# A change to a kernel

A Trainium2 kernel in Tile for eight cores. Each change is traced through the code before it is run; then its result is given, and at the end why.

## The inputs

From the reference program:

~~~python
D_MODEL = 1024
BATCH = 1
SEQ = 256
DEPTH = 2
MIX_WIDTH = D_MODEL
CONV_WIDTH = MIX_WIDTH // 2
CONV_GROUPS = 4
CONV_WIN = 31
DN_WIDTH = MIX_WIDTH - CONV_WIDTH
DN_HEADS = 4
DN_HEAD_DIM = DN_WIDTH // DN_HEADS
SHORT_CONV = 4
CHUNK = 64
D_FF_DENSE = 2816
N_EXPERTS = 8
TOP_K = 2
D_FF_EXPERT = 3584
N_DENSE = (DEPTH + 1) // 2
N_MOE = DEPTH // 2
DEEPNORM_ALPHA = (2 * DEPTH) ** 0.25
DEEPNORM_BETA = (8 * DEPTH) ** -0.25
LN_EPS = 1e-5
RMS_EPS = 1e-6
L2_EPS = 1e-6
IN_SIZES = (CONV_WIDTH, CONV_WIDTH, DN_WIDTH, DN_WIDTH, DN_WIDTH, DN_WIDTH, DN_HEADS, DN_HEADS)
IN_COLS = sum(IN_SIZES)
IN_SPLITS = tuple(int(s) for s in np.cumsum(IN_SIZES)[:-1])
kernel_name = "hybrid_conformer_deltanet_deepnorm_moe"
_drawn_inputs = setup_float32
def setup_float32(seed: int = 0) -> dict:
    key = jax.random.key(0)
    ks = jax.random.split(key, 24)
    f32 = jnp.float32
    nrm = lambda k, shape, scale: jax.random.normal(k, shape, f32) * scale
    dt = jnp.exp(jax.random.uniform(ks[8], (DEPTH, DN_HEADS), f32, np.log(1e-3), np.log(1e-1)))
    return {
        "x": nrm(ks[0], (BATCH, SEQ, D_MODEL), 1.0),
        "w_in": nrm(ks[1], (DEPTH, D_MODEL, IN_COLS), D_MODEL ** -0.5),
        "conv_dw_w": nrm(ks[2], (DEPTH, CONV_WIN, CONV_WIDTH), CONV_WIN ** -0.5),
        "conv_dw_b": nrm(ks[3], (DEPTH, CONV_WIDTH), 0.02),
        "conv_ln_g": 1.0 + nrm(ks[4], (DEPTH, CONV_WIDTH), 0.02),
        "conv_ln_b": nrm(ks[5], (DEPTH, CONV_WIDTH), 0.02),
        "short_conv_w": nrm(ks[6], (DEPTH, SHORT_CONV, 3 * DN_WIDTH), SHORT_CONV ** -0.5),
        "a_log": jnp.log(jax.random.uniform(ks[7], (DEPTH, DN_HEADS), f32, 1.0, 16.0)),
        "dt_bias": dt + jnp.log(-jnp.expm1(-dt)),
        "out_norm_g": 1.0 + nrm(ks[9], (DEPTH, DN_HEAD_DIM), 0.02),
        "w_out": nrm(ks[10], (DEPTH, MIX_WIDTH, D_MODEL), MIX_WIDTH ** -0.5 * DEEPNORM_BETA),
        "ln_mix_g": 1.0 + nrm(ks[11], (DEPTH, D_MODEL), 0.02),
        "ln_mix_b": nrm(ks[12], (DEPTH, D_MODEL), 0.02),
        "ffn_w_gate": nrm(ks[13], (N_DENSE, D_MODEL, D_FF_DENSE), D_MODEL ** -0.5),
        "ffn_w_up": nrm(ks[14], (N_DENSE, D_MODEL, D_FF_DENSE), D_MODEL ** -0.5),
        "ffn_w_down": nrm(ks[15], (N_DENSE, D_FF_DENSE, D_MODEL), D_FF_DENSE ** -0.5 * DEEPNORM_BETA),
        "router_w": nrm(ks[16], (N_MOE, D_MODEL, N_EXPERTS), D_MODEL ** -0.5),
        "moe_w_gate": nrm(ks[17], (N_MOE, N_EXPERTS, D_MODEL, D_FF_EXPERT), D_MODEL ** -0.5),
        "moe_w_up": nrm(ks[18], (N_MOE, N_EXPERTS, D_MODEL, D_FF_EXPERT), D_MODEL ** -0.5),
        "moe_w_down": nrm(ks[19], (N_MOE, N_EXPERTS, D_FF_EXPERT, D_MODEL), D_FF_EXPERT ** -0.5 * DEEPNORM_BETA),
        "ln_ffn_g": 1.0 + nrm(ks[20], (DEPTH, D_MODEL), 0.02),
        "ln_ffn_b": nrm(ks[21], (DEPTH, D_MODEL), 0.02),
    }
def setup_float32(seed=0):
    import zlib
    import numpy as np
    out = dict(_drawn_inputs(seed))
    spreads = {}
    factors = {'conv_dw_b': 4.045, 'conv_ln_g': 5.105, 'conv_ln_b': 5.693, 'out_norm_g': 8.0}
    for name, (base, spread) in spreads.items():
        noise = np.random.default_rng([zlib.crc32(name.encode()), seed]).standard_normal(out[name].shape)
        drawn = base * np.exp(spread * noise) if base else spread * noise
        out[name] = __import__('jax').numpy.asarray(drawn.astype(out[name].dtype))
    for name, factor in factors.items():
        out[name] = (out[name] * factor).astype(out[name].dtype)
    return out
def setup_inputs():
    return {k: jnp.asarray(v).astype(jnp.bfloat16) for k, v in setup_float32(0).items()}
~~~

## The kernel

This version passes the check below. Parts that the changes do not touch are left out, as marked.

~~~python
import ml_dtypes
import numpy as np
from concourse import bass, mybir
F32 = mybir.dt.float32
BF16 = mybir.dt.bfloat16
I32 = mybir.dt.int32
U32 = mybir.dt.uint32
AF = mybir.ActivationFunctionType
OP = mybir.AluOpType
AX = mybir.AxisListType
G8 = [list(range(8))]
ALL = ("core_a", "core_b", "hbm")
ALPHA = float(4 ** 0.25)
LN_EPS = 1e-5
RMS_EPS = 1e-6
L2_EPS = 1e-6
NSLOT = 8
def input_shard_spec():
    return {
        "conv_dw_w": (None, None, ALL),
        "conv_dw_b": (None, ALL),
        "out_norm_g": (None, "hbm"),
# ... lines 23 to 31 left out
def _consts():
    p = np.arange(128)
    i, j = np.meshgrid(p, p)
    f = {}
    f["ident"] = (i == j)
    f["triu"] = (j <= i)
    f["iota8"] = np.broadcast_to(np.arange(8)[None, :], (128, 8))
    g = {}
    g["ident"] = (i == j)
    g["e64"] = (np.arange(64)[None, :] == (p % 64)[:, None])
    lo = j > i
# ... lines 43 to 49 left out
    g["m128L"] = lo & (i // 32 != j // 32)
    res = []
    for h in (f, g):
        offs, o = {}, 0
        for n in h:
            offs[n] = (o, h[n].shape[1])
            o += h[n].shape[1]
        res += [np.ascontiguousarray(np.concatenate([h[n].astype(np.float32) for n in h], axis=1)), offs]
    return res
def kernel(tc, ins, outs):
    nc = tc.nc
    V, S, PE, PL, SY = nc.vector, nc.scalar, nc.tensor, nc.gpsimd, nc.sync
# ... lines 62 to 65 left out
    cdram = nc.inline_tensor(carr, name="kconsts")
    bdram = nc.inline_tensor(barr.astype(ml_dtypes.bfloat16), name="kbconsts")
    with tc.sbuf_pool(name="cst", bufs=1) as cp, tc.sbuf_pool(name="wts", bufs=1) as wp, \
            tc.sbuf_pool(name="act", bufs=1) as ap_, tc.psum_pool(name="ps", bufs=6) as pp, \
            tc.psum_pool(name="py", bufs=1) as py:
        def mm(o, l, r, start=True, stop=True):
            return PE.matmul(o, l, r, start=start, stop=stop)
        def psum(shape, dt=F32):
            return pp.tile(shape, dt, name="mmp", tag="mmp")
        SHARED = {"xtok": ("b4", 2), "rf": ("b4", 2), "xa": ("b4", 2), "lvf": ("b4", 2),
                  "th": ("t2", 1), "xr": ("t2", 1), "yb": ("gb", 1), "xg": ("b4", 2),
                  "sg": ("t1", 2), "cvv": ("t1", 2), "tv": ("t1", 2), "bar": ("t1", 2),
                  "mt": ("ft", 2), "hT": ("hp", 1), "P": ("E8", 1), "Pg": ("ML", 1), "PgT": ("sq", 1),
                  "ct": ("t1", 2), "cn": ("z", 1)}
        def sb(shape, dt, name, bufs=1):
            tag, bufs = SHARED.get(name, (name, bufs))
            return ap_.tile(shape, dt, name=name, tag=tag, bufs=bufs)
        def bc(a, shape):
            return a.to_broadcast(shape)
        order = mybir.DependencyInfo(mybir.DependencyClass.NoSync, mybir.DependencyReason.DATA)
        acts = {"set": None, "since": []}
        def act(**kw):
            i_ = S.activation(**kw)
            if acts["set"] is not None:
                tc.add_manual_dep(i_.ins, acts["set"].ins.name, order, reason="table set")
            acts["since"].append(i_)
            return i_
        def tables(name):
            i_ = S.preload_act_table_set(name)
            for k in acts["since"]:
                tc.add_manual_dep(i_.ins, k.ins.name, order, reason="table set")
            if acts["set"] is not None:
                tc.add_manual_dep(i_.ins, acts["set"].ins.name, order, reason="table set")
            acts["set"], acts["since"] = i_, []
        tables("natural_log_exp_and_others")
        epsc = cp.tile([128, 4], F32, name="epsc")
# ... lines 102 to 104 left out
        def rsqrt(o, i, eps):
            act(out=o, in_=i, func=AF.Ln, bias=eps)
            act(out=o, in_=o, func=AF.Exp, scale=-0.5)
        def gate_div(o, e, num):
            V.tensor_scalar(out=e, in0=e, scalar1=1.0, scalar2=None, op0=OP.add)
            V.reciprocal(out=e, in_=e)
            V.tensor_tensor(out=o, in0=num, in1=e, op=OP.mult)
        xtok = sb([128, 2, 1024], BF16, "xtok")
        SY.dma_start(out=xtok[:], in_=ins["x"][0].rearrange("(j p) d -> p j d", p=128))
        cb = cp.tile([128, barr.shape[1]], BF16, name="cb")
        cf = cp.tile([128, carr.shape[1]], F32, name="cf")
        def C(n):
            o, w = coff[n]
            return cf[:, o:o + w]
        def CB(n):
            o, w = boff[n]
            return cb[:, o:o + w]
        ident, e64 = CB("ident"), CB("e64")
        def gated(inst, after):
            if after is not None:
                tc.add_manual_dep(inst.ins, after.ins.name,
                                  mybir.DependencyInfo(mybir.DependencyClass.Sync, mybir.DependencyReason.DATA),
                                  reason="load order")
        def load(o, i, after=None, eng=None):
            gated((eng or SY).dma_start(out=o, in_=i), after)
        def load_win(l, after=None, w=None):
            first = w is None
            if first:
                w = wp.tile([128, 8, 520], BF16, name="win", tag="win", bufs=1)
            W = ins["w_in"][l].rearrange("(k p) c -> p k c", p=128)
# ... lines 135 to 145 left out
        def load_wout(l, after=None):
            w = wp.tile([128, 8, 1024], BF16, name="wout", tag="wout", bufs=1)
            W = ins["w_out"][l]
            load(w[0:64], W[0:512, :].rearrange("(r p) d -> p r d", p=64), after)
            load(w[64:128], W[512:1024, :].rearrange("(r p) d -> p r d", p=64), after)
            return w
# ... lines 152 to 158 left out
        SCW = ins["short_conv_w"].rearrange("l j c -> (l j) c")
        w0 = wp.tile([128, 8, 520], BF16, name="win", tag="win", bufs=1)
# ... lines 161 to 185 left out
        def slot(extra=0):
            if extra == 1:
                x1 = wp.tile([128, 8, 520], BF16, name="win", tag="win", bufs=1)
                x2 = wp.tile([128, 8, 1024], BF16, name="wout", tag="wout", bufs=1)
                x1, x2 = x1[:].rearrange("p a b -> p (a b)"), x2[:].rearrange("p a b -> p (a b)")
                extras.append([x2[:, k * 2048:(k + 1) * 2048] for k in range(1, 4)])
                return x1[:, 0:2048], x1[:, 2048:4096], x2[:, 0:2048]
            if extra == 2:
                return tuple(extras[0])
            return tuple(wp.tile([128, 2048], BF16, name=n, tag=n, bufs=NSLOT) for n in ("mg", "mu", "md"))
        extras = []
        s1, s2 = slot(), slot()
        FG = ins["ffn_w_gate"][0].rearrange("(k p) c -> p k c", p=128)
        FU = ins["ffn_w_up"][0].rearrange("(k p) c -> p k c", p=128)
# ... lines 200 to 205 left out
        def load_ffn(after):
            load(fda, ins["ffn_w_down"][0, 0:256].rearrange("(k p) d -> p k d", p=128), after)
            load(fdb, ins["ffn_w_down"][0, 256:352], after)
        rw = wp.tile([128, 8, 8], BF16, name="rw")
# ... lines 210 to 213 left out
        moe_w, tiles, unit = [], [], [0]
        def preload(n, after=None):
            for _ in range(n):
                gidx, kind = divmod(unit[0], 3)
                unit[0] += 1
                e, i = divmod(gidx, 7)
                if kind == 0:
                    t = slot(max(0, gidx - 7) if gidx < 10 else 0)
                    moe_w.append((t[0][:].rearrange("p (k c) -> p k c", k=8), t[1][:].rearrange("p (k c) -> p k c", k=8), t[2][:].rearrange("p (k d) -> p k d", k=2)))
                src = (Wg[e, :, :, i * 256:(i + 1) * 256], Wu[e, :, :, i * 256:(i + 1) * 256], Wd[e, :, 2 * i:2 * i + 2, :])[kind]
                load(moe_w[gidx][kind], src, after)
        zer4 = cp.tile([128, 512], BF16, name="zer4")
        V.memset(zer4[:], 0.0)
        zer = zer4[:, 0:128]
        onesd = cp.tile([128, 128], BF16, name="onesd")
        V.memset(onesd[:], 1.0 / 1024)
        ones1 = cp.tile([128, 128], BF16, name="ones1")
        V.memset(ones1[:], 1.0)
        ones5 = cp.tile([128, 64], BF16, name="ones5")
        V.memset(ones5[0:64, :], 1.0 / 512)
        V.memset(ones5[64:128, :], 1.0 / 128)
        onesf = cp.tile([128, 128], F32, name="onesf")
        PL.memset(onesf[:], 1.0)
        rwf = cp.tile([128, 8, 8], F32, name="rwf")
        pcol = cp.tile([128, 154], F32, name="pcol")
        acol = cp.tile([128, 4], F32, name="acol")
        dqs, dcs = [], []
        def prep_small():
            psa = psum([128, 58], BF16)
            PE.transpose(psa[:], stA[:], ident[0:58, 0:58])
            V.tensor_copy(out=pcol[:, 0:58], in_=psa[:])
            pal = psum([128, 4])
            mm(pal[:], ones1[0:1, :], alr[:])
            act(out=acol[:, 0:2], in_=pal[:, 0:2], func=AF.Exp)
            V.tensor_copy(out=acol[:, 2:4], in_=pal[:, 2:4])
        def prep_small2():
            psb = psum([128, 96], BF16)
            PE.transpose(psb[:], stB[:], ident[0:96, 0:96])
            V.tensor_copy(out=pcol[:, 58:154], in_=psb[:])
        def prep(l):
            dq = wp.tile([128, 3, 4, 128], BF16, name="dq%d" % l)
            def diag(E, k):
                E.tensor_tensor(out=dq[:, k], in0=ident.unsqueeze(1).to_broadcast([128, 4, 128]),
                                in1=pcol[:, 34 + 8 * k + 4 * l:38 + 8 * k + 4 * l].unsqueeze(2).to_broadcast([128, 4, 128]), op=OP.mult)
            diag(V if l == 0 else PL, 1)
            dc = wp.tile([128, 16, 64], BF16, name="dc%d" % l)
            PL.tensor_tensor(out=dc[:], in0=e64.unsqueeze(1).to_broadcast([128, 16, 64]),
                             in1=pcol[:, 16 * l:16 * l + 16].unsqueeze(2).to_broadcast([128, 16, 64]), op=OP.mult)
            diag(PL, 0)
            PL.tensor_tensor(out=dq[0:64, 2, :, 0:64], in0=ident[0:64, 0:64].unsqueeze(1).to_broadcast([64, 4, 64]),
                             in1=pcol[0:64, 50 + 4 * l:54 + 4 * l].unsqueeze(2).to_broadcast([64, 4, 64]), op=OP.mult)
            dqs.append(dq)
            dcs.append(dc)
        def lnp(l, k):
            o = 58 + 32 + 16 * k + 8 * l
            return pcol[:, o:o + 8]
        def follow(i_, after):
            if after is not None:
                tc.add_manual_dep(i_.ins, after.ins.name, order, reason="order")
            return i_
        def warm(n, after):
            if n == 0:
                return
            pz = psum([128, 512])
            for _ in range(n):
                i_ = mm(pz[:], zer, zer4[:])
                if after is not None:
                    tc.add_manual_dep(i_.ins, after.ins.name, order, reason="clock")
        def exchange(dst, src, **kw):
            with tc.collective(replica_groups=G8, shared_outs=[dst], sems=1) as cc:
                (recv,) = cc.sems
                inc = cc.remote_dma_broadcast_einops(dst, src, remote_sem=recv, **kw)
                cc.wait_inc(recv, inc, acquire=[dst])
        lnlast = [None]
        def layernorm(pm, xres, g, b, nwarm):
            B3 = [128, 8, 32]
            z = sb(B3, F32, "z")
            zz = sb([128, 8, 2, 32], BF16, "zz")
            V.scalar_tensor_tensor(out=z[:], in0=xres[:], scalar=ALPHA, in1=pm, op0=OP.mult, op1=OP.add)
            act(out=zz[:, :, 1, :], in_=z[:], func=AF.Square)
            V.tensor_copy(out=zz[:, :, 0, :], in_=z[:])
            pst = psum([128, 2, 32])
            for c in range(8):
                i_ = mm(pst[:], onesd[:], zz[:, c], start=c == 0, stop=c == 7)
            warm(nwarm, i_)
            st = sb([128, 2, 32], F32, "st")
            V.tensor_copy(out=st[:], in_=pst[:])
            v = sb([128, 32], F32, "lnv")
            V.tensor_tensor(out=v[:], in0=st[:, 0], in1=st[:, 0], op=OP.mult)
            V.tensor_tensor(out=v[:], in0=st[:, 1], in1=v[:], op=OP.subtract)
            i_ = V.tensor_scalar(out=v[:], in0=v[:], scalar1=0.0, scalar2=None, op0=OP.max)
            rsqrt(v[:], v[:], LNE)
            follow(V.tensor_tensor(out=z[:], in0=z[:], in1=st[:, 0].unsqueeze(1).to_broadcast(B3), op=OP.subtract), i_)
            V.tensor_tensor(out=z[:], in0=z[:], in1=g.unsqueeze(2).to_broadcast(B3), op=OP.mult)
            xb = sb(B3, BF16, "xb", bufs=2)
            xo = sb(B3, F32, "xo", bufs=2)
            H3 = [128, 4, 32]
            for h in range(2):
                hs = slice(4 * h, 4 * h + 4)
                V.tensor_tensor(out=z[:, hs], in0=z[:, hs], in1=v[:].unsqueeze(1).to_broadcast(H3), op=OP.mult)
                lnlast[0] = V.tensor_tensor(out=xb[:, hs], in0=z[:, hs], in1=b[:, hs].unsqueeze(2).to_broadcast(H3), op=OP.add)
                PL.tensor_tensor(out=xo[:, hs], in0=z[:, hs], in1=b[:, hs].unsqueeze(2).to_broadcast(H3), op=OP.add)
            return xo, xb
        def gather_x(xb):
            xT = sb([128, 8, 8, 32], BF16, "xT")
            with tc.collective(replica_groups=G8, shared_outs=[xT[:]], sems=1) as cc:
                (recv,) = cc.sems
                inc = 0
                for h in range(2):
                    hs = slice(4 * h, 4 * h + 4)
                    inc += cc.remote_dma_broadcast_einops(xT[:, :, hs].rearrange("p r c t -> p r (c t)"), xb[:, hs].rearrange("p c t -> p (c t)"),
                                                          remote_sem=recv, repeat="R p f -> S p R f")
                cc.wait_inc(recv, inc, acquire=[xT[:]])
            return xT
        warm(10, None)
        xT = sb([128, 8, 8, 32], BF16, "xT")
        for c4 in range(2):
            pt = psum([128, 4, 2, 128], BF16)
            for c in range(4):
                for j in range(2):
                    PE.transpose(pt[:, c, j, :], xtok[:, j, (4 * c4 + c) * 128:(4 * c4 + c + 1) * 128], ident)
            for c in range(4):
                src = pt[:, c].rearrange("p j (r t) -> p (j r) t", t=32)
                (V.tensor_copy if c4 else S.copy)(out=xT[:, :, 4 * c4 + c, :], in_=src)
        prep_small()
        prep(0)
        xown = sb([128, 8, 32], F32, "xo", bufs=2)
        V.tensor_copy(out=xown[:], in_=xT[:, bass.ds(pid_v, 1), :, :].rearrange("p o c t -> p (o c) t"))
        def sigm(e, x, after=None):
            follow(act(out=e, in_=x, func=AF.Exp, scale=-1.0), after)
            act(out=e, in_=e, func=AF.Ln, bias=1.0)
            return act(out=e, in_=e, func=AF.Exp, scale=-1.0)
        def mixer(l, xT, xown, npre):
            w = win[l]
            def proj(lo, n=128):
                p = psum([n, 256])
                for c in range(8):
                    i_ = mm(p[:], w[:, c, lo:lo + n], xT[:, :, c, :], start=c == 0, stop=c == 7)
                return p, i_
            hold = py.tile([128, 512], F32, name="pyA", tag="pyA", bufs=1)
            hold2 = py.tile([128, 512], F32, name="pyB", tag="pyB", bufs=1)
            hp = sb([128, 3, 259], BF16, "hp")
            PL.memset(hp[:, :, 0:3], 0.0)
            hc = sb([128, 288], BF16, "hc")
            PL.memset(hc[:, 0:32], 0.0)
            pk, mark0 = proj(256)
            S.copy(out=hp[:, 1, 3:259], in_=pk[:])
            pbr = psum([8, 256])
            def pba_(a, b):
                for c in range(a, b):
                    mm(pbr[:], w[:, c, 512:520], xT[:, :, c, :], start=c == 0, stop=c == 7)
            pba_(0, 4)
            dq, dc = dqs[l], dcs[l]
            pkc = psum([128, 256])
            for j in range(4):
# ... lines 369 to 373 left out
            for c in range(4):
                mm(pcv[:], w[:, c, 0:128], xT[:, :, c, :], start=c == 0, stop=False)
            pba = psum([128, 2, 8])
            for c in range(2):
                PE.transpose(pba[:, c], bar[:, c * 128:(c + 1) * 128], C("ident")[0:8, 0:8])
            for c in range(4, 8):
                mm(pcv[:], w[:, c, 0:128], xT[:, :, c, :], start=False, stop=c == 7)
            qk_ = sb([128, 2, 256], F32, "qk")
            th = sb([128, 2, 256], F32, "th")
# ... lines 383 to 407 left out
            gfin = V.tensor_tensor(out=gh[:, 1], in0=glb[:], in1=gh[:, 0], op=OP.subtract)
            def rows(o, k, m, start=True, stop=False):
                for t_ in range(2):
                    mm(o, gh[:, t_, k:k + 1].to_broadcast([128, 128]), m, start=start and t_ == 0, stop=stop and t_ == 1)
# ... lines 412 to 419 left out
            RA = hold[:, 0:256].rearrange("p (a b) -> p a b", b=128)
            RC = hold[:, 256:512].rearrange("p (a b) -> p a b", b=128)
# ... lines 422 to 444 left out
            EL = sb([128, 2, 128], BF16, "EL")
# ... lines 446 to 452 left out
            BB = sb([128, 2, 2, 128], BF16, "BB", bufs=2)
# ... lines 454 to 460 left out
            def f_q(c):
                return lambda: mm(pq[:], w[:, c, 128:256], xT[:, :, c, :], start=c == 0, stop=c == 7)
            def f_qc(j):
                return lambda: mm(pqc[:], dq[:, 0, j], hp[:, 0, j:j + 256], start=j == 0, stop=j == 3)
            def f_t(m):
                return lambda: mm(pcc[:], dc[:, m], hc[:, 2 * m:2 * m + 256], start=m == 0, stop=m == 15)
            queue += [f_t(m) for m in range(4)] + [f_q(c) for c in range(8)] + [f_t(m) for m in range(4, 16)] + [f_qc(j) for j in range(4)]
            def fill(n, after):
                for _ in range(n):
                    if queue:
                        after = follow(queue.pop(0)(), after)
                return after
# ... lines 473 to 477 left out
            W = sb([128, 2, 2, 128], BF16, "W", bufs=2)
# ... lines 479 to 481 left out
            def ev(c, o, i):
                lastev[c] = (V.tensor_copy if c else S.copy)(out=o, in_=i)
                return lastev[c]
            def both(dst, src):
                for c in range(2):
                    ev(c, dst[:, c], src[c][:])
# ... lines 488 to 491 left out
            NL = sb([128, 2, 2, 128], BF16, "NL")
            ML = sb([128, 2, 2, 128], BF16, "ML")
# ... lines 494 to 525 left out
            T = apply_pow(T4, 5)
# ... lines 527 to 531 left out
            DA = sb([128, 3, 128], BF16, "DA")
            nb = sb([128, 2], F32, "nb")
            fin_ = {}
            def stage(T, k, n, f1, f2, f3):
# ... lines 536 to 540 left out
                B = sb([128, 2, 2, 128], BF16, "BB", bufs=2)
# ... lines 542 to 545 left out
                T = apply_pow(Wn, n, fin_.get("pcs"), fin_.get("cst"))
# ... lines 547 to 554 left out
            def f1a(i_):
                V.tensor_tensor(out=vz[:], in0=pv[:], in1=tvz[:], op=OP.mult)
                V.tensor_scalar(out=src1[64:128], in0=vz[64:128], scalar1=pcol[64:128, 32 + l:33 + l], scalar2=None, op0=OP.mult)
            def f2a():
                V.scalar_tensor_tensor(out=NL[:, 1], in0=pkk[:, 0:2], scalar=-1.0, in1=ML[:, 1], op0=OP.mult, op1=OP.mult)
            def f3a():
                i_ = V.tensor_scalar(out=src1[0:64], in0=pcc[:], scalar1=pcol[0:64, 32 + l:33 + l], scalar2=None, op0=OP.add)
                if l == 0:
                    load_ffn(i_)
                    win.append(load_win(1, i_))
                preload(npre[0], i_)
                act(out=th[:, 0], in_=pqc[:], func=AF.Exp, scale=-1.0)
                act(out=th[:, 0], in_=th[:, 0], func=AF.Ln, bias=1.0)
            T = stage(T, 0, 5, f1a, f2a, f3a)
# ... lines 569 to 571 left out
            RD = hold[:, 0:384].rearrange("p (a b) -> p a b", b=128)
# ... lines 573 to 602 left out
            def f2b():
                fin_["stat"] = conv_stats()
                pnq = psum([128, 256])
                follow(mm(pnq[:], ones1[:], sq[:, 0]), fin_["pcs"])
                follow(act(out=rn[:, 0], in_=pnq[:], func=AF.Ln, bias=L2E), fin_["cs"])
                act(out=rn[:, 0], in_=rn[:, 0], func=AF.Exp, scale=-0.5)
                for c in range(3):
                    follow(act(out=DA[:, c], in_=RD[:, c], func=AF.Exp, bias=nG[:, c:c + 1]), fin_["cs"])
                V.tensor_tensor(out=N10[:], in0=pkk[:, 2], in1=DA[:, 2], op=OP.mult)
            def f3b():
                V.tensor_tensor(out=qn, in0=qk_[:, 0], in1=rn[:, 0], op=OP.mult)
            T = stage(T, 1, 0, f1b, f2b, f3b)
# ... lines 615 to 618 left out
            at = sb([128, 3, 128], BF16, "at")
# ... lines 620 to 663 left out
            on = sb([128, 8, 32], BF16, "on")
# ... lines 665 to 680 left out
            return layernorm(pm[:], xown, lnp(l, 0), lnp(l, 1), 14 if l == 0 else 7), mark0
        def exch_halves(src):
            rf = sb([128, 8, 256], BF16, "rf")
            with tc.collective(replica_groups=G8, shared_outs=[rf[:]], sems=1) as cc:
                (recv,) = cc.sems
                inc = 0
                for h in range(2):
                    inc += cc.remote_dma_broadcast_einops(rf[:, :, 128 * h:128 * h + 128], src[:, h].rearrange("p s c t -> p s (c t)"),
                                                          remote_sem=recv, rearrange="R p S f -> S p R f")
                cc.wait_inc(recv, inc, acquire=[rf[:]])
            return rf
        def reduce_and_norm(src, xown, l):
            rf = exch_halves(src)
            pm = psum([128, 8, 32])
            for r in range(8):
                i_ = mm(pm[:].rearrange("p c t -> p (c t)"), ident, rf[:, r].rearrange("p (h g x) -> p g h x", h=2, g=2), start=r == 0, stop=r == 7)
            return layernorm(pm[:], xown, lnp(l, 2), lnp(l, 3), 14)
        (xown, xb), _ = mixer(0, xT, xown, (0, 2))
# ... lines 699 to 703 left out
        PL.tensor_copy(out=rwf[:], in_=rw[:])
# ... lines 705 to 716 left out
        fsrc = sb([128, 2, 8, 4, 32], BF16, "msrc")
        for d2 in (0, 2, 1, 3):
            pf = psum([128, 2, 256])
            for k in range(2):
                dc = 2 * d2 + k
                for m, mw in ((0, 128), (1, 128), (2, 96)):
                    wd_ = fda[:, m, dc * 128:(dc + 1) * 128] if m < 2 else fdb[:, dc * 128:(dc + 1) * 128]
                    mm(pf[:, k], wd_, hT[0:mw, m], start=m == 0, stop=m == 2)
            i_ = (V.tensor_copy if d2 > 1 else S.copy)(
                out=fsrc[:, d2 % 2, :, 2 * (d2 // 2):2 * (d2 // 2) + 2, :].rearrange("p s c t -> p c s t"),
                in_=pf[:].rearrange("p c (s t) -> p c s t", t=32))
        preload(3, i_)
        xown, xb = reduce_and_norm(fsrc, xown, 0)
        preload(11, lnlast[0])
        xT = gather_x(xb)
        (xown, xb), _ = mixer(1, xT, xown, (3, 7))
        tables("exp_and_others")
        pl = psum([32, 8])
        for c in range(8):
            mm(pl[:], xown[:, c, :], rwf[:, c, :], start=c == 0, stop=c == 7)
        mx = sb([32, 8], F32, "mx")
        lg = sb([32, 8], F32, "lg")
        V.tensor_copy(out=lg[:], in_=pl[:])
        V.max(out=mx[:], in_=lg[:])
        ex = sb([32, 4], F32, "ex")
        V.tensor_tensor(out=ex[:, 0:1], in0=mx[:, 1:2], in1=mx[:, 0:1], op=OP.subtract)
        act(out=ex[:, 1:2], in_=ex[:, 0:1], func=AF.Exp)
        mi = sb([32, 8], U32, "mi")
        V.max_index(out=mi[:], in_max=mx[:], in_values=lg[:])
        mif = sb([32, 8], F32, "mif")
        V.tensor_copy(out=mif[:], in_=mi[:])
        V.tensor_scalar(out=ex[:, 2:3], in0=ex[:, 1:2], scalar1=1.0, scalar2=None, op0=OP.add)
        V.reciprocal(out=ex[:, 2:3], in_=ex[:, 2:3])
        V.tensor_tensor(out=ex[:, 3:4], in0=ex[:, 1:2], in1=ex[:, 2:3], op=OP.mult)
        oh = sb([32, 2, 8], F32, "oh")
        i8 = C("iota8")[0:32]
        for k in range(2):
            V.tensor_scalar(out=oh[:, k], in0=i8, scalar1=mif[:, k:k + 1], scalar2=ex[:, 2 + k:3 + k], op0=OP.is_equal, op1=OP.mult)
        xr = sb([32, 1040], BF16, "xr")
        xr_i = V.tensor_tensor(out=xr[:, 1024:1032], in0=oh[:, 0], in1=oh[:, 1], op=OP.add)
        ptx = [psum([32, 512], BF16) for _ in range(2)]
        for c in range(8):
            i_ = PE.transpose(ptx[c // 4][:, (c % 4) * 128:(c % 4) * 128 + 128], xb[:, c, :], ident)
        S.copy(out=xr[:, 0:512], in_=ptx[0][:])
        V.tensor_copy(out=xr[:, 512:1024], in_=ptx[1][:])
        warm(16, i_)
        xa = sb([128, 2, 1040], BF16, "xa")
        with tc.collective(replica_groups=G8, shared_outs=[xa[:]], sems=1) as cc:
            (recv,) = cc.sems
            inc = 0
            for lo, hi in ((0, 1024), (1024, 1032)):
                for j in range(2):
                    inc += cc.remote_dma_broadcast_einops(xa[:, j, lo:hi], xr[16 * j:16 * j + 16, lo:hi], remote_sem=recv, repeat="R p f -> S (R p) f")
            cc.wait_inc(recv, inc, acquire=[xa[:]])
        cw = sb([128, 2, 2], F32, "cw")
        e0 = pid_v // 2 * 2
        cwv = xa[:, :, bass.ds(1024 + e0, 2)]
        mk = sb([128, 2, 2], BF16, "mk")
        mk_i = V.tensor_scalar(out=mk[:], in0=cwv, scalar1=0.0, scalar2=None, op0=OP.is_gt)
        ppos = psum([128, 3, 2])
        mm(ppos[:, 0:2], CB("triu"), mk[:], start=True, stop=False)
        mm(ppos[:, 1], ones1[:], mk[:, 0], start=False, stop=True)
        for j in range(2):
            mm(ppos[:, 2], ones1[:], mk[:, j], start=j == 0, stop=j == 1)
        pos = sb([128, 2, 2], BF16, "pos")
        V.tensor_tensor(out=pos[:], in0=ppos[:, 0:2], in1=mk[:], op=OP.mult)
        P = sb([128, 2, 2, 128], BF16, "P")
        Pg = sb([128, 2, 2, 128], BF16, "Pg")
        for e in range(2):
            V.tensor_tensor(out=P[:, e], in0=CB("iota").unsqueeze(1).to_broadcast([128, 2, 128]),
                            in1=pos[:, :, e:e + 1].to_broadcast([128, 2, 128]), op=OP.is_equal)
        cnt = sb([1, 2], I32, "cnt")
        cnt_raw = sb([1, 2], F32, "cntr")
        V.tensor_copy(out=cnt_raw[:], in_=ppos[0:1, 2])
        V.tensor_scalar(out=cnt[:], in0=ppos[0:1, 2], scalar1=1.0, scalar2=128.0, op0=OP.max, op1=OP.min)
        big = sb([1, 1], I32, "big")
        V.tensor_tensor(out=big[:], in0=cnt_raw[:, 0:1], in1=cnt_raw[:, 1:2], op=OP.max)
        V.tensor_scalar(out=cw[:], in0=cwv, scalar1=0.5, scalar2=None, op0=OP.mult)
        for e in range(2):
            for j in range(2):
                PL.tensor_scalar(out=Pg[:, j, e], in0=P[:, e, j], scalar1=cw[:, j, e:e + 1], scalar2=None, op0=OP.mult)
        pgs = []
        for _ in range(4):
            pz = psum([128, 2, 2, 128])
            mm(pz[:].rearrange("p a b c -> p (a b c)"), zer, zer4[:], stop=len(pgs) > 0)
            pgs.append(pz)
        xg = sb([128, 2, 8, 128], BF16, "xg")
        shr = []
        def shape(e):
            n_e = PE.value_load(cnt[0:1, e:e + 1], min_val=1, max_val=128)
            sr = PE.shape_register(e)
            PE.move_shape([sr], [[(1, n_e)]])
            shr.append(sr)
        def gather(e, cs=(0, 1, 2, 3)):
            for c4 in cs:
                pg = psum([128, 2, 128])
                for c in range(2):
                    for j in range(2):
                        i_ = mm(pg[:, c], xa[:, j, (2 * c4 + c) * 128:(2 * c4 + c + 1) * 128], P[:, e, j], start=j == 0, stop=j == 1)
                (V.tensor_copy if c4 % 2 else S.copy)(out=xg[:, e, 2 * c4:2 * c4 + 2], in_=pg[:])
        def turn_p(Pg):
            PgT = sb([128, 2, 8, 2, 16], BF16, "PgT")
            ptp = psum([128, 2, 2, 128], BF16)
            for j in range(2):
                for e in range(2):
                    PE.transpose(ptp[:, e, j], Pg[:, j, e], ident)
            for e in range(2):
                V.tensor_copy(out=PgT[:, e].rearrange("p s j q -> p j s q"), in_=ptp[:, e].rearrange("p j (s q) -> p j s q", q=16))
            return PgT
        yb = sb([128, 2, 1024], BF16, "yb")
        ypsum = [py.tile([128, 4, 128], F32, name=n_, tag=n_, bufs=1) for n_ in ("pyA", "pyB")]
        def zero_y():
            for t_ in ypsum:
                mm(t_[:].rearrange("p a b -> p (a b)"), zer, zer4[:], stop=False)
        yT = sb([128, 8, 128], BF16, "yT")
        def down(item):
            e, i, hm, md = item
            if i == 0:
                zero_y()
            for dc in range(8):
                for k in range(2):
                    mm(ypsum[dc // 4][:, dc % 4].shape_from_register(shr[e]), md[:, k, dc * 128:(dc + 1) * 128],
                       hm[:, k].shape_from_register(shr[e]), start=False, stop=i == 6 and k == 1 and dc % 4 == 3)
            if i == 6:
                for q in (0, 2, 1, 3):
                    (V.tensor_copy if q > 1 else S.copy)(out=yT[:, 2 * q:2 * q + 2], in_=ypsum[q // 2][:, 2 * (q % 2):2 * (q % 2) + 2])
        def turn(e):
            for q in (0, 2, 1, 3):
                pt_ = psum([128, 256], BF16)
                for k in range(2):
                    PE.transpose(pt_[:, k * 128:(k + 1) * 128], yT[:, 2 * q + k], ident)
                (V.tensor_copy if q > 1 else S.copy)(out=yb[:, e, 256 * q:256 * q + 256], in_=pt_[:])
        def gate_up(gidx, cs):
            mg, mu, _ = moe_w[gidx]
            e = gidx // 7
            for c in cs if len(cs) < 8 else [None]:
                for wi, ww in ((0, mg), (1, mu)):
                    for k in range(2):
                        for c_ in (cs if c is None else [c]):
                            mm(pgs[gidx % 4][:, wi, k].shape_from_register(shr[e]), ww[:, c_, k * 128:(k + 1) * 128],
                               xg[:, e, c_].shape_from_register(shr[e]), start=c_ == 0 and gidx > 0, stop=c_ == 7 and (gidx > 0 or wi + k == 2))
        preload(30 - unit[0], xr_i)
        gather(0)
# ... lines 860 to 863 left out
        for gidx in range(14):
            e, i = divmod(gidx, 7)
            while unit[0] < 3 * gidx + 3:
                preload(1)
            pg, md = pgs[gidx % 4], moe_w[gidx][2]
            if gidx:
                gate_up(gidx, list(range(8)))
            if 1 <= gidx <= 4:
                gather(1, [gidx - 1])
            if gidx == 5:
                PgT = turn_p(Pg)
            if gidx == 9:
                big_r = nc.values_load(big[0:1, 0:1], min_val=0, max_val=256)
            if gidx == 3:
                shape(1)
            if pend is not None:
                down(pend)
            if gidx == 8:
                turn(0)
            t = sb([128, 2, 128], F32, "mt", bufs=2)
            act(out=t[:], in_=pg[:, 0], func=AF.Tanh, scale=0.5)
            V.scalar_tensor_tensor(out=t[:], in0=t[:], scalar=1.0, in1=pg[:, 0], op0=OP.add, op1=OP.mult)
            hm = sb([128, 2, 128], BF16, "hm", bufs=3)
            V.tensor_tensor(out=hm[:], in0=t[:], in1=pg[:, 1], op=OP.mult)
            pend = (e, i, hm, md)
        down(pend)
        turn(1)
        tables("natural_log_exp_and_others")
        msrc = sb([128, 2, 8, 4, 32], BF16, "msrc")
        for d2 in (0, 2, 1, 3):
            pf = psum([128, 2, 256])
            for k in range(2):
                dc = 2 * d2 + k
                for e in range(2):
                    i_ = mm(pf[:, k], yb[:, e, dc * 128:(dc + 1) * 128], PgT[:, e].rearrange("p s j q -> p (s j q)"), start=e == 0, stop=e == 1)
            (V.tensor_copy if d2 > 1 else S.copy)(
                out=msrc[:, d2 % 2, :, 2 * (d2 // 2):2 * (d2 // 2) + 2, :].rearrange("p s c t -> p c s t"),
                in_=pf[:].rearrange("p c (s t) -> p c s t", t=32))
        with tc.If(big_r > 128):
            pos2 = sb([128, 2, 2], BF16, "pos2")
            V.tensor_scalar(out=pos2[:], in0=pos[:], scalar1=-128.0, scalar2=None, op0=OP.add)
            P2 = sb([128, 2, 2, 128], BF16, "P")
            Pg2 = sb([128, 2, 2, 128], BF16, "Pg")
            for e in range(2):
                V.tensor_tensor(out=P2[:, e], in0=CB("iota").unsqueeze(1).to_broadcast([128, 2, 128]),
                                in1=pos2[:, :, e:e + 1].to_broadcast([128, 2, 128]), op=OP.is_equal)
                for j in range(2):
                    V.tensor_scalar(out=Pg2[:, j, e], in0=P2[:, e, j], scalar1=cw[:, j, e:e + 1], scalar2=None, op0=OP.mult)
            PgT2 = turn_p(Pg2)
            tables("exp_and_others")
            xg2 = sb([128, 2, 8, 128], BF16, "xg")
            for e in range(2):
                for c in range(8):
                    p_ = psum([128, 128])
                    for j in range(2):
                        mm(p_[:], xa[:, j, c * 128:(c + 1) * 128], P2[:, e, j], start=j == 0, stop=j == 1)
                    V.tensor_copy(out=xg2[:, e, c], in_=p_[:])
            for e in range(2):
                for i in range(7):
                    t_ = slot()
# ... lines 924 to 928 left out
                    for wi, ww in ((0, mg), (1, mu)):
                        for k in range(2):
                            for c in range(8):
                                mm(pg[:, wi, k], ww[:, c, k * 128:(k + 1) * 128], xg2[:, e, c], start=c == 0, stop=c == 7)
                    t = sb([128, 2, 128], F32, "mt", bufs=2)
                    act(out=t[:], in_=pg[:, 0], func=AF.Tanh, scale=0.5)
                    V.scalar_tensor_tensor(out=t[:], in0=t[:], scalar=1.0, in1=pg[:, 0], op0=OP.add, op1=OP.mult)
                    hm = sb([128, 2, 128], BF16, "hm", bufs=3)
                    V.tensor_tensor(out=hm[:], in0=t[:], in1=pg[:, 1], op=OP.mult)
                    if i == 0:
                        zero_y()
                    for dc in range(8):
                        for k in range(2):
                            mm(ypsum[dc // 4][:, dc % 4], md[:, k, dc * 128:(dc + 1) * 128], hm[:, k], start=False, stop=i == 6 and k == 1 and dc % 4 == 3)
                for q in range(4):
                    V.tensor_copy(out=yT[:, 2 * q:2 * q + 2], in_=ypsum[q // 2][:, 2 * (q % 2):2 * (q % 2) + 2])
                turn(e)
            for d2 in range(4):
                pf = psum([128, 2, 256])
                for k in range(2):
                    dc = 2 * d2 + k
                    for e in range(2):
                        mm(pf[:, k], yb[:, e, dc * 128:(dc + 1) * 128], PgT2[:, e].rearrange("p s j q -> p (s j q)"), start=e == 0, stop=e == 1)
                mv = msrc[:, d2 % 2, :, 2 * (d2 // 2):2 * (d2 // 2) + 2, :].rearrange("p s c t -> p c s t")
                for c in range(2):
                    V.tensor_tensor(out=mv[:, c], in0=mv[:, c], in1=pf[:, c].rearrange("p (s t) -> p s t", t=32), op=OP.add)
            tables("natural_log_exp_and_others")
        warm(9, None)
        rf = exch_halves(msrc)
        pm = psum([128, 8, 32])
        for r in range(8):
            mm(pm[:].rearrange("p c t -> p (c t)"), ident, rf[:, r].rearrange("p (h g x) -> p g h x", h=2, g=2), start=r == 0, stop=r == 7)
        xo, xb = layernorm(pm[:], xown, lnp(1, 2), lnp(1, 3), 0)
        pto = [psum([32, 512], BF16) for _ in range(2)]
        for c in range(8):
            PE.transpose(pto[c // 4][:, (c % 4) * 128:(c % 4) * 128 + 128], xb[:, c, :], ident)
        xf = sb([32, 1040], BF16, "xr")
        V.tensor_copy(out=xf[:, 0:512], in_=pto[0][:])
        S.copy(out=xf[:, 512:1024], in_=pto[1][:])
        fin = sb([128, 2, 1040], BF16, "xa")
        with tc.collective(replica_groups=G8, shared_outs=[fin[:]], sems=2) as cc:
            incs = []
            for h in range(2):
                incs.append(0)
                for j in range(2):
                    incs[h] += cc.remote_dma_broadcast_einops(fin[:, j, 512 * h:512 * h + 512], xf[16 * j:16 * j + 16, 512 * h:512 * h + 512], remote_sem=cc.sems[h], repeat="R p f -> S (R p) f")
            for h in range(2):
                cc.wait_inc(cc.sems[h], incs[h], acquire=[fin[:, :, 512 * h:512 * h + 512]])
                for j in range(2):
                    (SY if j else S).dma_start(out=out[0].rearrange("(r j p) d -> j r p d", r=8, j=2)[j][:, :, 512 * h:512 * h + 512], in_=fin[:, j, 512 * h:512 * h + 512])
~~~

## The check

Each version is built for the chip and then run in the instruction-level simulator with its race detector on. The run must end, and the outputs must be finite and agree with the reference within bounds. A version can fail by a data race, a semaphore race, a deadlock, NaN or inf, wrong values, a read of memory that it has not written, or a refusal by the build. The simulator fills memory that was never written with NaN and refuses most reads of bytes that still belong to an earlier tile. Tile gives a tile its slot at its first write; tiles of one tag take their slots in the order in which the code first writes them, while other ready work may be reordered; a deadlock over slots is found when the kernel is built. The race detector takes semaphore waits and drains, with what follows from them, as order. Queue order serves between TensorE's matmuls and transposes, except in the row-tile case below; on another engine it does not order a compute instruction's write after an earlier compute instruction's read, whatever the distance. It also counts as data races, when nothing orders them, two engines on one PSUM bank and 32-partition quadrant, reads included; two matmuls from different row tiles of one tiling mode into one bank and quadrant; and two Pool instructions in which different Q7 cores both read or both write the same 16 partitions, the cores being counted from each operand's start partition. A wait on an engine's compute instruction covers its earlier compute instructions. Most reads of SBUF or PSUM bytes last written under another tensor's name are refused, padding included.

## Change 1, to the kernel above

~~~diff
--- before.py
+++ after.py
@@ -72,8 +72,8 @@
             return PE.matmul(o, l, r, start=start, stop=stop)
         def psum(shape, dt=F32):
             return pp.tile(shape, dt, name="mmp", tag="mmp")
-        SHARED = {"xtok": ("b4", 2), "rf": ("b4", 2), "xa": ("b4", 2), "lvf": ("b4", 2),
-                  "th": ("t2", 1), "xr": ("t2", 1), "yb": ("gb", 1), "xg": ("b4", 2),
+        SHARED = {"xtok": ("b4", 2), "rf": ("b4", 2), "lvf": ("b4", 2),
+                  "th": ("t2", 1), "xr": ("t2", 1), "fin": ("gb", 1), "yb": ("gb", 1), "xg": ("b4", 2),
                   "sg": ("t1", 2), "cvv": ("t1", 2), "tv": ("t1", 2), "bar": ("t1", 2),
                   "mt": ("ft", 2), "hT": ("hp", 1), "P": ("E8", 1), "Pg": ("ML", 1), "PgT": ("sq", 1),
                   "ct": ("t1", 2), "cn": ("z", 1)}
@@ -285,7 +285,7 @@
                 inc = cc.remote_dma_broadcast_einops(dst, src, remote_sem=recv, **kw)
                 cc.wait_inc(recv, inc, acquire=[dst])
         lnlast = [None]
-        def layernorm(pm, xres, g, b, nwarm):
+        def layernorm(pm, xres, g, b, nwarm, res=True):
             B3 = [128, 8, 32]
             z = sb(B3, F32, "z")
             zz = sb([128, 8, 2, 32], BF16, "zz")
@@ -306,13 +306,14 @@
             follow(V.tensor_tensor(out=z[:], in0=z[:], in1=st[:, 0].unsqueeze(1).to_broadcast(B3), op=OP.subtract), i_)
             V.tensor_tensor(out=z[:], in0=z[:], in1=g.unsqueeze(2).to_broadcast(B3), op=OP.mult)
             xb = sb(B3, BF16, "xb", bufs=2)
-            xo = sb(B3, F32, "xo", bufs=2)
+            xo = sb(B3, F32, "xo", bufs=2) if res else None
             H3 = [128, 4, 32]
             for h in range(2):
                 hs = slice(4 * h, 4 * h + 4)
                 V.tensor_tensor(out=z[:, hs], in0=z[:, hs], in1=v[:].unsqueeze(1).to_broadcast(H3), op=OP.mult)
                 lnlast[0] = V.tensor_tensor(out=xb[:, hs], in0=z[:, hs], in1=b[:, hs].unsqueeze(2).to_broadcast(H3), op=OP.add)
-                PL.tensor_tensor(out=xo[:, hs], in0=z[:, hs], in1=b[:, hs].unsqueeze(2).to_broadcast(H3), op=OP.add)
+                if res:
+                    PL.tensor_tensor(out=xo[:, hs], in0=z[:, hs], in1=b[:, hs].unsqueeze(2).to_broadcast(H3), op=OP.add)
             return xo, xb
         def gather_x(xb):
             xT = sb([128, 8, 8, 32], BF16, "xT")
@@ -786,11 +787,7 @@
             V.tensor_tensor(out=P[:, e], in0=CB("iota").unsqueeze(1).to_broadcast([128, 2, 128]),
                             in1=pos[:, :, e:e + 1].to_broadcast([128, 2, 128]), op=OP.is_equal)
         cnt = sb([1, 2], I32, "cnt")
-        cnt_raw = sb([1, 2], F32, "cntr")
-        V.tensor_copy(out=cnt_raw[:], in_=ppos[0:1, 2])
         V.tensor_scalar(out=cnt[:], in0=ppos[0:1, 2], scalar1=1.0, scalar2=128.0, op0=OP.max, op1=OP.min)
-        big = sb([1, 1], I32, "big")
-        V.tensor_tensor(out=big[:], in0=cnt_raw[:, 0:1], in1=cnt_raw[:, 1:2], op=OP.max)
         V.tensor_scalar(out=cw[:], in0=cwv, scalar1=0.5, scalar2=None, op0=OP.mult)
         for e in range(2):
             for j in range(2):
@@ -823,7 +820,7 @@
             for e in range(2):
                 V.tensor_copy(out=PgT[:, e].rearrange("p s j q -> p j s q"), in_=ptp[:, e].rearrange("p j (s q) -> p j s q", q=16))
             return PgT
-        yb = sb([128, 2, 1024], BF16, "yb")
+        yb0 = yb = sb([128, 2, 1024], BF16, "yb")
         ypsum = [py.tile([128, 4, 128], F32, name=n_, tag=n_, bufs=1) for n_ in ("pyA", "pyB")]
         def zero_y():
             for t_ in ypsum:
@@ -840,7 +837,8 @@
             if i == 6:
                 for q in (0, 2, 1, 3):
                     (V.tensor_copy if q > 1 else S.copy)(out=yT[:, 2 * q:2 * q + 2], in_=ypsum[q // 2][:, 2 * (q % 2):2 * (q % 2) + 2])
-        def turn(e):
+        def turn(e, yb=None):
+            yb = yb if yb is not None else yb0
             for q in (0, 2, 1, 3):
                 pt_ = psum([128, 256], BF16)
                 for k in range(2):
@@ -872,6 +870,16 @@
                 gather(1, [gidx - 1])
             if gidx == 5:
                 PgT = turn_p(Pg)
+            if gidx == 3:
+                mk8 = sb([128, 2, 8], BF16, "mk8")
+                V.tensor_scalar(out=mk8[:], in0=xa[:, :, 1024:1032], scalar1=0.0, scalar2=None, op0=OP.is_gt)
+                pc8 = psum([128, 8])
+                for j in range(2):
+                    mm(pc8[:], ones1[:], mk8[:, j], start=j == 0, stop=j == 1)
+                bigf = sb([1, 8], F32, "bigf")
+                V.max(out=bigf[:], in_=pc8[0:1, :])
+                big = sb([1, 1], I32, "big")
+                V.tensor_copy(out=big[:], in_=bigf[:, 0:1])
             if gidx == 9:
                 big_r = nc.values_load(big[0:1, 0:1], min_val=0, max_val=256)
             if gidx == 3:
@@ -899,6 +907,31 @@
             (V.tensor_copy if d2 > 1 else S.copy)(
                 out=msrc[:, d2 % 2, :, 2 * (d2 // 2):2 * (d2 // 2) + 2, :].rearrange("p s c t -> p c s t"),
                 in_=pf[:].rearrange("p c (s t) -> p c s t", t=32))
+        warm(9, i_)
+        def finish():
+            rf = exch_halves(msrc)
+            pm = psum([128, 8, 32])
+            for r in range(8):
+                mm(pm[:].rearrange("p c t -> p (c t)"), ident, rf[:, r].rearrange("p (h g x) -> p g h x", h=2, g=2), start=r == 0, stop=r == 7)
+            _, xb = layernorm(pm[:], xown, lnp(1, 2), lnp(1, 3), 0, False)
+            pto = [psum([32, 512], BF16) for _ in range(2)]
+            for c in range(8):
+                PE.transpose(pto[c // 4][:, (c % 4) * 128:(c % 4) * 128 + 128], xb[:, c, :], ident)
+            xf = sb([32, 1040], BF16, "xr")
+            V.tensor_copy(out=xf[:, 0:512], in_=pto[0][:])
+            S.copy(out=xf[:, 512:1024], in_=pto[1][:])
+            fin = sb([128, 2, 1024], BF16, "fin")
+            with tc.collective(replica_groups=G8, shared_outs=[fin[:]], sems=2) as cc:
+                incs = []
+                for h in range(2):
+                    incs.append(0)
+                    for j in range(2):
+                        incs[h] += cc.remote_dma_broadcast_einops(fin[:, j, 512 * h:512 * h + 512], xf[16 * j:16 * j + 16, 512 * h:512 * h + 512], remote_sem=cc.sems[h], repeat="R p f -> S (R p) f")
+                for h in range(2):
+                    cc.wait_inc(cc.sems[h], incs[h], acquire=[fin[:, :, 512 * h:512 * h + 512]])
+                    for j in range(2):
+                        (SY if j else S).dma_start(out=out[0].rearrange("(r j p) d -> j r p d", r=8, j=2)[j][:, :, 512 * h:512 * h + 512], in_=fin[:, j, 512 * h:512 * h + 512])
+        finish()
         with tc.If(big_r > 128):
             pos2 = sb([128, 2, 2], BF16, "pos2")
             V.tensor_scalar(out=pos2[:], in0=pos[:], scalar1=-128.0, scalar2=None, op0=OP.add)
@@ -911,6 +944,7 @@
                     V.tensor_scalar(out=Pg2[:, j, e], in0=P2[:, e, j], scalar1=cw[:, j, e:e + 1], scalar2=None, op0=OP.mult)
             PgT2 = turn_p(Pg2)
             tables("exp_and_others")
+            yb2 = sb([128, 2, 1024], BF16, "yb")
             xg2 = sb([128, 2, 8, 128], BF16, "xg")
             for e in range(2):
                 for c in range(8):
@@ -942,37 +976,15 @@
                             mm(ypsum[dc // 4][:, dc % 4], md[:, k, dc * 128:(dc + 1) * 128], hm[:, k], start=False, stop=i == 6 and k == 1 and dc % 4 == 3)
                 for q in range(4):
                     V.tensor_copy(out=yT[:, 2 * q:2 * q + 2], in_=ypsum[q // 2][:, 2 * (q % 2):2 * (q % 2) + 2])
-                turn(e)
+                turn(e, yb2)
             for d2 in range(4):
                 pf = psum([128, 2, 256])
                 for k in range(2):
                     dc = 2 * d2 + k
                     for e in range(2):
-                        mm(pf[:, k], yb[:, e, dc * 128:(dc + 1) * 128], PgT2[:, e].rearrange("p s j q -> p (s j q)"), start=e == 0, stop=e == 1)
+                        mm(pf[:, k], yb2[:, e, dc * 128:(dc + 1) * 128], PgT2[:, e].rearrange("p s j q -> p (s j q)"), start=e == 0, stop=e == 1)
                 mv = msrc[:, d2 % 2, :, 2 * (d2 // 2):2 * (d2 // 2) + 2, :].rearrange("p s c t -> p c s t")
                 for c in range(2):
                     V.tensor_tensor(out=mv[:, c], in0=mv[:, c], in1=pf[:, c].rearrange("p (s t) -> p s t", t=32), op=OP.add)
             tables("natural_log_exp_and_others")
-        warm(9, None)
-        rf = exch_halves(msrc)
-        pm = psum([128, 8, 32])
-        for r in range(8):
-            mm(pm[:].rearrange("p c t -> p (c t)"), ident, rf[:, r].rearrange("p (h g x) -> p g h x", h=2, g=2), start=r == 0, stop=r == 7)
-        xo, xb = layernorm(pm[:], xown, lnp(1, 2), lnp(1, 3), 0)
-        pto = [psum([32, 512], BF16) for _ in range(2)]
-        for c in range(8):
-            PE.transpose(pto[c // 4][:, (c % 4) * 128:(c % 4) * 128 + 128], xb[:, c, :], ident)
-        xf = sb([32, 1040], BF16, "xr")
-        V.tensor_copy(out=xf[:, 0:512], in_=pto[0][:])
-        S.copy(out=xf[:, 512:1024], in_=pto[1][:])
-        fin = sb([128, 2, 1040], BF16, "xa")
-        with tc.collective(replica_groups=G8, shared_outs=[fin[:]], sems=2) as cc:
-            incs = []
-            for h in range(2):
-                incs.append(0)
-                for j in range(2):
-                    incs[h] += cc.remote_dma_broadcast_einops(fin[:, j, 512 * h:512 * h + 512], xf[16 * j:16 * j + 16, 512 * h:512 * h + 512], remote_sem=cc.sems[h], repeat="R p f -> S (R p) f")
-            for h in range(2):
-                cc.wait_inc(cc.sems[h], incs[h], acquire=[fin[:, :, 512 * h:512 * h + 512]])
-                for j in range(2):
-                    (SY if j else S).dma_start(out=out[0].rearrange("(r j p) d -> j r p d", r=8, j=2)[j][:, :, 512 * h:512 * h + 512], in_=fin[:, j, 512 * h:512 * h + 512])
+            finish()
~~~

### Trace

1. Hunks in order.
 - `SHARED`: `xa` leaves tag `b4` and gets its own tag `xa` with one buffer; `fin` joins `yb` in tag `gb`, one buffer.
 - `layernorm` gains `res=True`; with False no `xo` tile and no Pool add.
 - `cnt_raw` and the old `big` go.
 - `yb0 = yb`; `turn(e, yb=None)` can write another tile.
 - At `gidx == 3`: `mk8`, `pc8` (one `mmp` bank), `bigf`, and a new `big`.
 - `warm(9, i_)` and `finish()` now stand before the `If`: `rf` in `b4`, `xf` in `t2`, `fin` in `gb`, three recv semaphores, DMAs to `out`.
 - In the `If`: `yb2` in `gb`, read by the `pf` matmuls, and a second `finish()`. The tail after the `If` goes.

2. Names and arguments. `layernorm(pm[:], xown, lnp(1, 2), lnp(1, 3), 0, False)` binds `nwarm=0`, `res=False`; `warm(0, ..)` returns at once. `_, xb` discards the None. The main path calls `turn(0)` and `turn(1)`, which fall to `yb0`; the `msrc` loop reads `yb`, the same tile. Inside the `If`, both the writer `turn(e, yb2)` and the reader name `yb2`. No read uses a stale name.

3. The new count, by values. `xr[:, 1024:1032]` holds the sum of two one-hot rows with gate weights, and the broadcast loop `((0, 1024), (1024, 1032))` fills columns 0 to 1031 of `xa` for j = 0 and 1. `mk8` reads exactly 1024:1032, so the unwritten padding 1032:1040 is not touched. `pc8` for j=0 starts and for j=1 stops: 128 + 128 tokens, giving eight counts of at most 256 in every row. `V.max` returns the top eight of eight values, so `bigf[:, 0:1]` is the largest. The cast to I32 is exact, and `max_val=256` holds.

4. Operands of that block. `pc8` is [128, 8] fp32, 32 bytes in one bank. `V.max` takes one PSUM input; the Trainium skill's PSUM page lets VectorE read any dtype there and limits an instruction to one PSUM tensor input. `ones1` is bf16 [128, 128] and `mk8[:, j]` bf16 [128, 8], so contraction is over 128 tokens. All legal. `big` is written at `gidx` 3, and `values_load` reads it at `gidx` 9.

5. PSUM slots. The pool has six `mmp` banks; four are `pgs`, held through trip 13, so two rotate. At trip 3, `gather(1, [2])` uses one and is copied out; `pc8` is first written after it in code and its only reader is `V.max`. At trip 4 the next `pg` and at trip 5 `ptp` follow. Can this jam? Nothing that frees `pc8` needs a later `mmp` tile, so a slot always comes free. `pc8` sits in a different bank from any `pgs` tile, so its start flag cannot clear their bits.

6. Does every core take the same branch? This matters now, because the second `finish()` puts collectives inside the `If`. The old `big` was taken from two experts chosen by `pid_v`, which would differ across cores. The new one comes from all eight columns of `xa`, and `xa` is the same broadcast data on every core. The comparison `> 128` therefore agrees on all eight, and no core waits for peers that skipped the block.

7. Is the largest count still right for the overflow? It is at least each local count, so a core with no overflow may enter. There `pos2 = pos - 128` is at most zero for every token. The `iota` constant is left out, and the `pos` of an unrouted token is already 0 and must match nothing, so non-positive values plausibly match nothing as well. The added contribution would then be zero; the decisive column is unseen, but cores with one overflowing expert relied on the same property for their other expert.

8. Tag `gb`, one slot. Order: `yb`, `fin` of the first `finish`, `yb2`, `fin` of the second. `yb`'s last read is in the `msrc` matmuls, which precede the first `fin`. `fin` is [128, 2, 1024] bf16, 4096 bytes, equal to `yb`. `yb2` waits for the output DMAs that read `fin`, and the second `fin` waits for the `pf` matmuls that read `yb2`. No tile is read after its successor is written, so no cycle arises.

9. Tag `b4`, two slots: `xg`, `rf`, `xg2`, `rf`. `xg` ends with `gate_up` of trip 13. `xa` must survive the first `finish` since `xg2` is built from `xa` inside the `If`; its own tag does that, and `fin` no longer competes for it. `cw` and `pos` have their own tiles. `xf` in `t2` follows `xr`, whose broadcast is long complete.

10. Residual input. `xown` comes from `mixer(1, ..)` in tag `xo` with two buffers. The final `layernorm` allocates no `xo`, so both calls read an intact `xown`. `z` is rewritten from scratch each time; `xb` has two buffers and the older one was last read for `ptx`.

11. Can `msrc` be changed while still being sent? The first exchange reads `msrc`, and the `V.tensor_tensor` adds in the `If` write it. Both are accesses of one tile, so a write-after-read dependency is recorded on the send. The second exchange reads after the adds. The two writes of `out` are likewise recorded on one DRAM tensor, second after first.

12. Activation tables. Natural log is set before the `msrc` loop; the first `finish` uses Square, Ln and Exp under it. Inside, `exp_and_others` depends on the acts in `since`, then Tanh runs, then natural log returns before the second `finish`. Nothing follows the `If`, so a skipped block leaves no wrong set behind.

13. `warm(9, i_)`: `i_` is the last `mm` of the loop. Nine matmuls into a private bank with an order edge on the same engine; closed.

14. Space. `xa` adds 2 x 1040 x 2 = 4160 bytes; each `b4` slot may shrink by 64; `mk8` and `bigf` take 32 bytes each and `cntr` goes. Net growth is about 4 KiB per partition. The full total cannot be formed from the printed lines, so a refusal for space remains a possibility only.

15. Weighing. The riskiest new access is the collective inside the `If`; its agreement across cores closes with `V.max(out=bigf[:], in_=pc8[0:1, :])` over all eight experts. Behaviour of the builder for a collective in a conditional block is not stated, and space is the other open point. No certain fault was found, so the forecast is that the version passes.

Verdict before the run: it passes the check (chance of passing: 73 in 100).

### Result

The version passed the check.

## Why change 1 passed

A near version deadlocked:

~~~text
concourse.bass_interp.DeadlockException: Deadlock detected!
Tile fin_2639 (needed by I-2640, InstRemoteDMABroadcastHostgenTriggerAnt from kernel.py::923) is waiting for a slot of tag 'gb' of pool 'act' (bufs=1); all of that tag's slots are held by yb_1626.
If the tiles on a line above must be live at the same time, raise bufs= for their tag or give some of them another tag.
Core 0, ins I-2642, InstRemoteDMABroadcastHostgenTriggerAnt from kernel.py::928 deadlocked waiting for instruction I-2640, InstRemoteDMABroadcastHostgenTriggerAnt from kernel.py::923 to complete in instruction I-2642
[cut]
~~~

From that version to this one (the hunks that bear on the fault; 2 others are left out):

~~~diff
--- before.py
+++ after.py
@@ -821,5 +821,5 @@
                 V.tensor_copy(out=PgT[:, e].rearrange("p s j q -> p j s q"), in_=ptp[:, e].rearrange("p j (s q) -> p j s q", q=16))
             return PgT
-        yb = sb([128, 2, 1024], BF16, "yb")
+        yb0 = yb = sb([128, 2, 1024], BF16, "yb")
         ypsum = [py.tile([128, 4, 128], F32, name=n_, tag=n_, bufs=1) for n_ in ("pyA", "pyB")]
         def zero_y():
@@ -838,5 +838,6 @@
                 for q in (0, 2, 1, 3):
                     (V.tensor_copy if q > 1 else S.copy)(out=yT[:, 2 * q:2 * q + 2], in_=ypsum[q // 2][:, 2 * (q % 2):2 * (q % 2) + 2])
-        def turn(e):
+        def turn(e, yb=None):
+            yb = yb if yb is not None else yb0
             for q in (0, 2, 1, 3):
                 pt_ = psum([128, 256], BF16)
@@ -944,4 +945,5 @@
             PgT2 = turn_p(Pg2)
             tables("exp_and_others")
+            yb2 = sb([128, 2, 1024], BF16, "yb")
             xg2 = sb([128, 2, 8, 128], BF16, "xg")
             for e in range(2):
@@ -975,5 +977,5 @@
                 for q in range(4):
                     V.tensor_copy(out=yT[:, 2 * q:2 * q + 2], in_=ypsum[q // 2][:, 2 * (q % 2):2 * (q % 2) + 2])
-                turn(e)
+                turn(e, yb2)
             for d2 in range(4):
                 pf = psum([128, 2, 256])
@@ -981,5 +983,5 @@
                     dc = 2 * d2 + k
                     for e in range(2):
-                        mm(pf[:, k], yb[:, e, dc * 128:(dc + 1) * 128], PgT2[:, e].rearrange("p s j q -> p (s j q)"), start=e == 0, stop=e == 1)
+                        mm(pf[:, k], yb2[:, e, dc * 128:(dc + 1) * 128], PgT2[:, e].rearrange("p s j q -> p (s j q)"), start=e == 0, stop=e == 1)
                 mv = msrc[:, d2 % 2, :, 2 * (d2 // 2):2 * (d2 // 2) + 2, :].rearrange("p s c t -> p c s t")
                 for c in range(2):
~~~

The easiest place to break was tag `gb`. `"fin": ("gb", 1)` and `"yb": ("gb", 1)` share one slot, and `finish()` now stands before the `If`. `fin` can take the slot only when every access to the old `yb` is behind it. The main path meets this: `turn(0)`, `turn(1)` and the `msrc` matmuls, the last uses of `yb0`, all precede the first `finish()`. Inside the `If`, `yb2 = sb([128, 2, 1024], BF16, "yb")` is a fresh tile, and both `turn(e, yb2)` and the `pf` matmuls name it. Lifetimes then follow as `yb`, `fin`, `yb2`, `fin`.

The near version kept plain `turn(e)` and `yb[:, e, ...]` inside the `If`. The old tile therefore stayed live past the first `fin`. The message says so: `fin_2639` waits for a slot of tag `gb` with `bufs=1`, held by `yb_1626`. The later uses stand in the `If`, which is scheduled as one unit and in which the second `finish()` must follow the first `fin`, so the slot never comes free. The deciding rule comes from the message and the check: live tiles of one tag need separate slots.

The collective inside the arm holds because `V.max(out=bigf[:], in_=pc8[0:1, :])` covers all eight experts, so every core takes the same branch.

On a chip. No chip run of this version is shown, and a pass in the simulator leaves that open.

The trace in hindsight. The forecast was right. Step 8 decided it, with the order `yb`, `fin`, `yb2`, `fin`; step 2 had checked that the arm's writer and reader both name `yb2`.

Step 5 is false in "held through trip 13": `pgs[2]` is last used at `gidx` 10, `pgs[3]` at 11 and `pgs[0]` at 12. All four are held at trip 3, so its result stands.

Step 10 is false in "the older one was last read for `ptx`" at the first `finish()`: there the older `xb` is the one from `reduce_and_norm`, last read in `gather_x`. The `ptx` one is replaced by the second call.

Step 7 rested on the left-out `iota` constant. The pass settles space and the builder's acceptance of a collective in the `If`; it does not show that the arm was taken.

To carry over. When a tile is put into a one-slot tag between two uses of another tile there, and the later uses cannot run before it is written, as inside a later `If` that must follow it, check that every later use names a fresh tile, or raise `bufs=` or give one of them another tag.
